# A change to a kernel

A Trainium2 kernel in raw Bass. Each change is traced through the code before it is run; then its result is given, and at the end why.

## The inputs

From the reference program:

~~~python
D_MODEL = 1024
BATCH = 1
SEQ = 256
DEPTH = 2
DEC_BATCH = 1
DEC_SEQ = 64
PAST_LEN = 512
CHUNK = 64
POOL_WINDOWS = (2, 4, 8, 16)
N_POOL_GROUPS = len(POOL_WINDOWS)
POOL_GW = D_MODEL // N_POOL_GROUPS
POOL_BUF = max(POOL_WINDOWS) - 1
WINDOW = 128
N_BACK = WINDOW // CHUNK
HEAD_DIM = 64
N_HEADS = D_MODEL // HEAD_DIM
N_KV_HEADS = 4
GROUP = N_HEADS // N_KV_HEADS
D_FF = 7 * D_MODEL // 2
N_EXPERTS = 8
TOP_K = 2
PLE_DIM = 256
EPS = 1e-6
N_A = DEPTH // 2
N_B = DEPTH - N_A
N_DENSE = (DEPTH + 1) // 2
N_MOE = DEPTH // 2
NEG = -1e30
kernel_name = 'yoco_pool_swa_sink_stream_step'
_drawn_inputs = setup_inputs
def setup_inputs(seed: int = 0) -> dict:
    key = jax.random.key(seed)
    ks = iter(jax.random.split(key, 40))
    f32 = jnp.float32
    def nrm(shape, scale=1.0):
        return jax.random.normal(next(ks), shape, f32) * scale
    kv_buf = _kv_buf_len()
    kvw = N_KV_HEADS * HEAD_DIM
    qw = N_HEADS * HEAD_DIM
    return {
        'x_prompt': nrm((BATCH, SEQ, D_MODEL)),
        'x_sample': nrm((DEC_BATCH, DEC_SEQ, D_MODEL)),
        'state_pool': nrm((N_A, DEC_BATCH, POOL_BUF, D_MODEL)),
        'cache_k': nrm((DEC_BATCH, kv_buf, N_KV_HEADS, HEAD_DIM)),
        'cache_v': nrm((DEC_BATCH, kv_buf, N_KV_HEADS, HEAD_DIM)),
        'p_prompt': nrm((DEPTH, BATCH, SEQ, PLE_DIM)),
        'p_sample': nrm((DEPTH, DEC_BATCH, DEC_SEQ, PLE_DIM)),
        'g_mix': 1.0 + nrm((DEPTH, D_MODEL), 0.05),
        'g_ffn': 1.0 + nrm((DEPTH, D_MODEL), 0.05),
        'g_ple': 1.0 + nrm((DEPTH, D_MODEL), 0.05),
        'g_kv': 1.0 + nrm((D_MODEL,), 0.05),
        'g_final': 1.0 + nrm((D_MODEL,), 0.05),
        'w_pool': nrm((N_A, N_POOL_GROUPS, POOL_GW, POOL_GW), POOL_GW ** -0.5),
        'pool_scale': 1.0 + nrm((N_A, D_MODEL), 0.1),
        'w_q': nrm((N_B, D_MODEL, qw), D_MODEL ** -0.5),
        'b_q': nrm((N_B, qw), 0.02),
        'w_k': nrm((D_MODEL, kvw), D_MODEL ** -0.5),
        'b_k': nrm((kvw,), 0.02),
        'w_v': nrm((D_MODEL, kvw), D_MODEL ** -0.5),
        'b_v': nrm((kvw,), 0.02),
        'w_o': nrm((N_B, qw, D_MODEL), qw ** -0.5),
        'sinks': nrm((N_B, N_HEADS), 0.5),
        'w1_dense': nrm((N_DENSE, D_MODEL, D_FF), D_MODEL ** -0.5),
        'w3_dense': nrm((N_DENSE, D_MODEL, D_FF), D_MODEL ** -0.5),
        'w2_dense': nrm((N_DENSE, D_FF, D_MODEL), D_FF ** -0.5),
        'w_router': nrm((N_MOE, D_MODEL, N_EXPERTS), D_MODEL ** -0.5),
        'b_router': nrm((N_MOE, N_EXPERTS), 0.01),
        'w1_moe': nrm((N_MOE, N_EXPERTS, D_MODEL, D_FF), D_MODEL ** -0.5),
        'w3_moe': nrm((N_MOE, N_EXPERTS, D_MODEL, D_FF), D_MODEL ** -0.5),
        'w2_moe': nrm((N_MOE, N_EXPERTS, D_FF, D_MODEL), D_FF ** -0.5),
        'w_ple_proj': nrm((DEPTH, PLE_DIM, D_MODEL), PLE_DIM ** -0.5),
        'w_ple_gate': nrm((DEPTH, D_MODEL, D_MODEL), D_MODEL ** -0.5),
    }
def setup_inputs(seed=0):
    import zlib
    import numpy as np
    out = dict(_drawn_inputs(seed))
    spreads = {}
    factors = {'g_ple': 2.957, 'b_q': 8.0, 'b_k': 3.053, 'sinks': 34.518, 'b_router': 4.858, 'b_v': 2.674}
    for name, (base, spread) in spreads.items():
        noise = np.random.default_rng([zlib.crc32(name.encode()), seed]).standard_normal(out[name].shape)
        drawn = base * np.exp(spread * noise) if base else spread * noise
        out[name] = __import__('jax').numpy.asarray(drawn.astype(out[name].dtype))
    for name, factor in factors.items():
        out[name] = (out[name] * factor).astype(out[name].dtype)
    return out
~~~

## The kernel

This version passes the check below. Parts that the changes do not touch are left out, as marked.

~~~python
import concourse.bass as bass
from concourse import mybir
from contextlib import ExitStack
F32 = mybir.dt.float32
F32R = mybir.dt.float32r
BF16 = mybir.dt.bfloat16
I32 = mybir.dt.int32
U32 = mybir.dt.uint32
ALU = mybir.AluOpType
ACT = mybir.ActivationFunctionType
AX = mybir.AxisListType
P = 128
D, TP, TS = 1024, 256, 64
T = TP + TS
KC = D // P
FF = 3584
FC = FF // P
NE = 8
# ... lines 19 to 24 left out
G_MIX0, G_FFN0, G_PLE0, G_KV, G_MIX1, G_FFN1, G_PLE1, G_FIN, POOL_SC, B_Q, B_K, B_V = range(12)
NVEC = 12
# ... lines 27 to 35 left out
Q_O = Q_Q + 4
Q_EMB = Q_O + 4
# ... lines 38 to 55 left out
def build(nc, A):
    ctx = ExitStack()
    with ctx:
        def sb(name, shape, dt=F32):
            return ctx.enter_context(nc.sbuf_tensor("s_" + name, shape, dt))
        def sem(name):
            return ctx.enter_context(nc.semaphore(name))
        PS = ctx.enter_context(nc.psum_tensor("PS", [P, 8, 512], F32))
# ... lines 64 to 67 left out
        G = sb("G", [P, FC * T])
        xT = sb("xT", [P, KC, T])
        hT = sb("hT", [P, KC, T])
        sq = sb("sq", [P, KC * T])
        pT = sb("pT", [P, 2 * T])
        vec = sb("vec", [P, NVEC, KC])
# ... lines 74 to 76 left out
        eps = sb("eps", [P, 1])
        ones = sb("ones", [P, P])
# ... lines 79 to 83 left out
        wr = sb("wr", [P, KC, NE])
        br = sb("br", [P, NE])
        lgT = sb("lgT", [NE, T])
        stdc, rsc = sb("stdc", [P, 3]), sb("rsc", [P, 3])
# ... lines 88 to 109 left out
        y_dram = nc.dram_tensor("y_dram", (T + P, D), F32, kind="Internal").ap()
        rows_dram = nc.dram_tensor("rows_dram", (T, D), F32, kind="Internal").ap()
# ... lines 112 to 119 left out
        xrows, hrows = view(G, 0, 3 * D, 3), view(G, 3 * D, 3 * D, 3)
        gB = view(G, 6 * D, D)
        steady, first = view(G, 7 * D, 4 * BAND, 4), view(G, 7 * D + 4 * BAND, 4 * BAND, 4)
        tail, head = view(G, 7 * D + 8 * BAND, 4 * TS, 4), view(G, 7 * D + 8 * BAND + 4 * TS, 16)
# ... lines 124 to 131 left out
        xw, yrows = view(G, 4 * T, KC * T, KC), view(G, 12 * T, 3 * D, 3)
        def squared(k):
            return sq3 if k < 5 else hT
        NKEY = TP + 128 + TS
# ... lines 136 to 143 left out
        hrow = view(G, pb0, 3 * D, 3)
        xrow = view(G, FC * T - D, D)
        yrow = view(G, pb0 - 640, D)
        yback = view(G, FC * T - 4 * D, 3 * D, 3)
# ... lines 148 to 151 left out
        x_loaded = [sem("x_loaded0"), sem("x_loaded1")]
        rows_loaded = [sem(f"rows_loaded{t}") for t in range(3)]
        g_loaded, ssq_ready, std3_ready, hrows_ready = sem("g_loaded"), sem("ssq_ready"), sem("std3_ready"), sem("hrows_ready")
        built, inv_ready, head_ready, bands, band_done = sem("built"), sem("inv_ready"), sem("head_ready"), sem("bands"), sem("band_done")
        vec_loaded, small_loaded, hist_loaded, p_loaded, cache_loaded = (sem(n) for n in (
            "vec_loaded", "small_loaded", "hist_loaded", "p_loaded", "cache_loaded"))
        raw_loaded = [sem(f"raw_loaded{s}") for s in range(NRAW)]
        pool_stored, kv_stored, y_stored = sem("pool_stored"), sem("kv_stored"), sem("y_stored")
        hi_ready, lo_ready, unit_done = sem("hi_ready"), sem("lo_ready"), sem("unit_done")
        slots_freed = sem("slots_freed")
# ... lines 162 to 167 stand in the diff
        silu_done, gu_ready, gh_ready, gl_ready = sem("silu_done"), sem("gu_ready"), sem("gh_ready"), sem("gl_ready")
        eple_ready, sig_ready = sem("eple_ready"), sem("sig_ready")
        k_ready, vT_ready, vt_done, v_ready, q_ready = (sem(n) for n in ("k_ready", "vT_ready", "vt_done", "v_ready", "q_ready"))
        masked, crossed = sem("masked"), sem("crossed")
        score_done, max_ready, exp_done, p_ready = sem("score_done"), sem("max_ready"), sem("exp_done"), sem("p_ready")
        pT_done, pT_ready, pv_done, oh_ready, ol_ready = sem("pT_done"), sem("pT_ready"), sem("pv_done"), sem("oh_ready"), sem("ol_ready")
        lgT_done, lgT_ready = sem("lgT_done"), sem("lgT_ready")
        lg_done, top_ready, gexp_ready, sel_ready, pos_done, routed = (sem(n) for n in (
            "lg_done", "top_ready", "gexp_ready", "sel_ready", "pos_done", "routed"))
        hrow_done, hrow_ready = sem("hrow_done"), sem("hrow_ready")
        ixs_ready, ixn_ready, empty_ready = sem("ixs_ready"), sem("ixn_ready"), sem("empty_ready")
        rows_stored, xrow_loaded, ix_ready, sn_ready, fetch_begun = sem("rows_stored"), sem("xrow_loaded"), sem("ix_ready"), sem("sn_ready"), sem("fetch_begun")
        msilu_done, gum_ready, t_done, th_ready, tl_ready = (sem(n) for n in ("msilu_done", "gum_ready", "t_done", "th_ready", "tl_ready"))
        P_ready, gath_done, xh_ready, xl_ready, slots_done, gs_ready = (sem(n) for n in (
            "P_ready", "gath_done", "xh_ready", "xl_ready", "slots_done", "gs_ready"))
        y_ready, y_summed, y_back, yT_done, y_added, stepped = (sem(n) for n in (
            "y_ready", "y_summed", "y_back", "yT_done", "y_added", "stepped"))
        number_ready, number_done, number_taken = sem("number_ready"), sem("number_done"), sem("number_taken")
        rs_ready, yfirst_ready, ysecond_ready = sem("rs_ready"), sem("yfirst_ready"), sem("ysecond_ready")
        PT_ready, yh_ready, yl_ready, scat_done, gate_ready, gpart_ready = (sem(n) for n in (
# ... lines 188 to 190 left out
        def _(sp):
# ... lines 192 to 203 left out
            for t in range(3):
                r = TS if t == 2 else P
# ... lines 206 to 210 left out
            sp.dma_start(vec[:, :, :], A["vec"]).then_inc(vec_loaded, 16)
            trunk(Q_UP + 1)
            for c in (0, 4):
                sp.dma_start(xT[:, c:c + 4, :], A["xT"][:, c * T:c * T + 4 * T].rearrange("p (k t) -> p k t", k=4)).then_inc(x_loaded[c // 4], 16)
# ... lines 215 to 218 left out
            sp.dma_start(wr[:, :, :], A["w_router"].rearrange("(k p) n -> p k n", p=P)).then_inc(small_loaded, 16)
# ... lines 220 to 244 left out
            for half in range(2):
                for t in range(3):
                    r = TS if t == 2 else P
                    o = 512 * half
                    sp.wait_ge(hrow_ready, 3 * half + t + 1)
# ... lines 250 to 278 left out
        def _(pool):
            pool.memset(ones[:, :], 1.0).then_inc(consts, 1)
            pool.memset(eps[:, :], EPS).then_inc(consts, 1)
            pool.iota(iota_i[:, :], pattern=[[1, 16]], base=1, channel_multiplier=0).then_inc(consts, 1)
            pool.dma_start(hrows[TS:TS + HIST, 2, :], A["hist"]).then_inc(hist_loaded, 16)
# ... lines 284 to 319 left out
            pool.memset(valid[TS:P, 2, :], 0.0).then_inc(consts, 1)
# ... lines 321 to 324 left out
            pool.dma_start(A["pool_sample"], hrows[TS - HIST:TS, 2, :]).then_inc(pool_stored, 16)
# ... lines 326 to 358 left out
        def _(act):
            act.sem_inc(sq_ready, KC)
            act.sem_inc(std_ready, 1)
            act.sem_inc(silu_done, 2)
            act.sem_inc(y_ready, 2)
            def hi(q, r=0):
# ... lines 365 to 367 left out
                for o in (0, UNIT // 2):
                    nc.scalar.activation(Sh[:, q % NSPL, o:o + UNIT // 2], raw[:, q % NRAW, o:o + UNIT // 2], ACT.Copy).then_inc(hi_ready, 1)
            tables = [0]
            def table(f):
                tables[0] += 1
                nc.scalar.activation(spare[:, tables[0]:tables[0] + 1], eps[:, :], f)
            def squares(k, c0, c1):
                for c in range(c0, c1):
                    act.wait_ge(x_ready, KC * (k - 1) + c + 1)
                    nc.scalar.activation(squared(k)[:, c, :], xT[:, c, :], ACT.Square).then_inc(sq_ready, 1)
            def root(k):
                act.wait_ge(stat_done, k + 1)
                nc.scalar.activation(std[:, :], PS[:, STATB[k], 0:T], ACT.Sqrt, bias=eps[:, :], scale=1.0 / D).then_inc(std_ready, 1)
            def root_columns(k):
                act.wait_ge(stat_done, k + 1)
                nc.scalar.activation(stdc[:, 0:2], PS[:, STATB[k], 0:2], ACT.Sqrt, bias=eps[:, :], scale=1.0 / D)
                nc.scalar.activation(stdc[0:TS, 2:3], PS[0:TS, STATB[k], 2:3], ACT.Sqrt, bias=eps[0:TS, :], scale=1.0 / D).then_inc(std_ready, 1)
            def weighted(g, k, c0, c1):
                out = hT if k == 4 else xw
                for c in range(c0, c1):
                    act.wait_ge(x_ready, KC * (k - 1) + c + 1)
                    nc.scalar.activation(out[:, c, :], xT[:, c, :], ACT.Copy, scale=vec[:, g, c:c + 1]).then_inc(h_ready, 1)
            def high_g(s, g, k, c0=0, c1=KC):
                for c in range(c0, c1):
                    act.wait_ge(x_ready, KC * (k - 1) + (c | (k == 1)) + 1)
                    nc.scalar.activation(operand(Ah, s, c), xT[:, c, :], ACT.Copy, scale=vec[:, g, c:c + 1]).then_inc(hh_ready, 1)
            act.wait_ge(consts, 2)
            table(ACT.Sqrt)
            for t in range(3):
                r = TS if t == 2 else P
                act.wait_ge(rows_loaded[t], 16)
                nc.scalar.activation(sq[0:r, D * (t % 2):D * (t % 2) + D], xrows[0:r, t, :], ACT.Square, accum_out=ssq[0:r, t:t + 1]).then_inc(ssq_ready, 1)
                act.wait_ge(ssq_ready, t + 1)
                nc.scalar.activation(std3[0:r, t:t + 1], ssq[0:r, t:t + 1], ACT.Sqrt, bias=eps[0:r, :], scale=1.0 / D).then_inc(std3_ready, 1)
            hi(0)
            for c in range(KC):
                act.wait_ge(band_done, c + 1)
                nc.scalar.activation(Ah3[:, c, :], PS[:, c, 0:T], ACT.Copy).then_inc(hh_ready, 1)
# ... lines 406 to 409 left out
            squares(1, 0, KC)
# ... lines 411 to 416 left out
            def high_gu(d, src):
                o = GUOFF[d]
                nc.scalar.activation(view(Ah, o, 2 * T), src, ACT.Copy).then_inc(gh_ready, 1)
# ... lines 420 to 445 left out
            table(ACT.Sqrt)
            act.wait_ge(p_loaded, 16)
            nc.scalar.activation(view(Ah, PA[0], 2 * T), pT[:, :], ACT.Copy).then_inc(ph_ready, 1)
            def embedding(layer, q, n):
                if n < KC - 1:
                    act.wait_ge(part_done, 7 * (15 + layer) + n + 1)
                else:
                    act.wait_ge(unit_done, q + 1)
                c = ORDS[layer][n]
                nc.scalar.activation(ep3s[layer][:, c, :], PS[:, EBANK[n] if layer else c, 0:T], ACT.Copy).then_inc(eple_ready, 1)
            def gate_phase(layer, k, s, g, q, r, ahead):
                for c in range(KC):
                    high_g(s, g, k, c, c + 1)
                    if not layer:
                        embedding(0, q, c)
                if ahead:
                    hi(q + 2, r)
                squares(k, 0, KC)
                table(ACT.Sqrt)
                if ahead:
                    hi(q + 3, r)
# ... lines 467 to 487 stand in the diff
                        act.wait_ge(hrow_done, 7 + t)
                        nc.scalar.activation(yrows[0:r, t, 0:512], PS[0:r, t, :], ACT.Copy, scale=rsc[0:r, t:t + 1]).then_inc(yfirst_ready, 1)
            gate_phase(0, 2, 2, G_PLE0, Q_PROJ, 0, True)
            act.wait_ge(unit_done, Q_PROJ + 5)
            high_g(3, G_KV, 3, 3, KC)
            squares(3, 0, KC)
            table(ACT.Sqrt)
# ... lines 495 to 506 left out
            for a in range(2):
                nc.scalar.activation(kTt[:, a, 0:TP], hT[:, a, 0:TP], ACT.Identity, bias=vec[:, B_K, a:a + 1])
                nc.scalar.activation(kTt[:, a, TP + 128:NKEY], hT[:, a, TP:T], ACT.Identity,
                                     bias=vec[:, B_K, a:a + 1]).then_inc(k_ready, 1)
            act.wait_ge(kvs_ready, 2)
            for a in range(2):
                nc.scalar.activation(vT[:, a, :], hT[:, 2 + a, :], ACT.Identity, bias=vec[:, B_V, a:a + 1]).then_inc(vT_ready, 1)
            hi(Q_V + 3)
            act.wait_ge(p_loaded, 32)
            nc.scalar.activation(view(Ah, PA[1], 2 * T), pT[:, :], ACT.Copy).then_inc(ph_ready, 1)
            def query(u):
                act.wait_ge(qs_ready, u + 1)
                for c in (2 * u, 2 * u + 1):
                    nc.scalar.activation(qT[:, c, :], hT[:, 4 + 2 * (u % 2) + c % 2, :], ACT.Identity, bias=vec[:, B_Q, c:c + 1]).then_inc(q_ready, 1)
                if u < 3:
                    hi(Q_Q + u + 3)
            def exps(j):
# ... lines 524 to 528 left out
                for h in range(2):
                    nc.scalar.activation(pp[:, b0 + h, 0:256], PS[:, b0 + h, 0:256], ACT.Exp, scale=0.125,
                                         bias=neg[:, h:h + 1], accum_out=acc[:, h:h + 1])
                    nc.scalar.activation(pp[:, b0 + h, 256:384], PS[:, b0 + h, 256:384], ACT.Exp, scale=0.125,
                                         bias=neg[:, 2 + h:3 + h], accum_out=acc[:, 2 + h:3 + h])
                nc.scalar.activation(psm[:, j % 2, 0:192].rearrange("p (b n) -> p b n", b=2), PS[:, b0:b0 + 2, 384:480], ACT.Exp,
                                     scale=0.125, bias=neg[:, 4:5], accum_out=acc[:, 4:5])
                nc.scalar.activation(st[:, o + 20:o + 25], st[:, o + 10:o + 15], ACT.Exp).then_inc(exp_done, 1)
            def high_o(j):
                act.wait_ge(pv_done, j + 1)
                nc.scalar.activation(Ah3[:, j, :], PS[:, PVBANK[j % 2], 0:T], ACT.Copy).then_inc(oh_ready, 1)
            table(ACT.Exp)
# ... lines 541 to 546 left out
            for j in range(KC):
                if 1 <= j < KC - 1:
                    exps(j + 1)
                for n in range(2):
                    act.wait_ge(pT_done, 2 * j + n + 1)
                    nc.scalar.activation(pTr[:, 2 * (j % 2) + n, :], PS[:, 5 + n, :], ACT.Copy).then_inc(pT_ready, 1)
                if j:
                    high_o(j - 1)
            high_o(KC - 1)
            hi(Q_O + 2)
            table(ACT.Sqrt)
            hi(Q_O + 3)
            for u in range(4):
                for c in (2 * u, 2 * u + 1):
                    squares(4, c, c + 1)
# ... lines 562 to 578 stand in the diff
            embedding(1, Q_EMB, 1)
            table(ACT.Silu)
            def high_x(hf, count):
                act.wait_ge(gath_done, count)
                nc.scalar.activation(view(Ah, 512 * hf, 512), PS[:, 1 + 3 * hf, :], ACT.Copy).then_inc(xh_ready, 1)
            hi(Q_O + 6)
            for n in range(2, KC):
                embedding(1, Q_EMB, n)
# ... lines 587 to 591 left out
            def turn(at, last):
                def high_t(b):
                    act.wait_ge(t_done, at(NBK) + (b + 1))
                    nc.scalar.activation(view(Ah, 1024 + 512 * (b % 2), 512), PS[:, 0, :], ACT.Copy).then_inc(th_ready, 1)
                for n in range(NU):
# ... lines 597 to 607 left out
                    if n == NU - 1:
# ... lines 609 to 612 left out
                        for hf in range(2):
                            if last:
                                nc.scalar.activation(view(ysh, 512 * hf, 512), PS[:, 6 + hf, :], ACT.Copy, scale=gs[:, 0:1]).then_inc(yh_ready, 1)
                            else:
                                nc.scalar.activation(yrow[:, 512 * hf:512 * hf + 512], PS[:, 6 + hf, :], ACT.Copy,
                                                     scale=gs[:, 0:1]).then_inc(y_ready, 1)
# ... lines 619 to 625 left out
        def _(pe):
            def mm(out, w, m, start, stop, **kw):
                return nc.tensor.matmul(out, w, m, start=start, stop=stop, **kw)
            def mm3(out, wh, wl, xh, xl, start, stop, **kw):
                mm(out, wh, xh, start, False, **kw)
                mm(out, wh, xl, False, False, **kw)
                return mm(out, wl, xh, False, stop, **kw)
# ... lines 633 to 641 left out
            def norm(k):
                pe.wait_ge(sum_ready, k)
                mm(PS[:, STATB[k], 0:T], ones[:, :], squared(k)[:, 0, :], True, True).then_inc(stat_done, 1)
            def norm_columns(k):
                pe.wait_ge(sum_ready, k)
                for t in range(3):
                    r = TS if t == 2 else P
                    last = mm(PS[0:r, STATB[k], t:t + 1], squared(k)[:, 0, P * t:P * t + r], ones[:, 0:1], True, True)
                last.then_inc(stat_done, 1)
            def banded(t, c):
                g, r = c // 2, TS + HIST if t == 2 else P
                o, n, w = ((0, BAND, first), (P, P, steady), (TP, TS, tail))[t]
                return mm(PS[:, c, o:o + n], hrows[0:r, t, P * c:P * c + P], w[0:r, g, 0:n], t == 0, t == 2, skip_group_check=True)
            pe.sem_inc(stat_done, 1)
# ... lines 656 to 680 left out
            def up_unit(j, r=0):
# ... lines 682 to 684 left out
                if own:
                    if j % 2:
                        pe.wait_ge(std_ready, 2)
# ... lines 688 to 705 left out
            def first_units():
# ... lines 707 to 712 left out
                pe.wait_ge(x_ready, 2)
# ... lines 714 to 717 left out
                pe.wait_ge(x_ready, 4)
# ... lines 719 to 751 left out
            def embed(layer, q, ns):
                wh, wl = unit(q, 2)
                pe.wait_ge(pl_ready, layer + 1)
                pAh, pAl = (view(x, PA[layer], 2 * T, 2) for x in (Ah, Al))
                for n in ns:
                    c = ORDS[layer][n]
                    bank = EBANK[n] if layer else c
                    if not layer:
                        pe.wait_ge(x_ready, KC + n + 1)
                    elif n < 6:
                        pe.wait_ge(hrow_ready, n + 1)
                    elif n == 7:
                        pe.wait_ge(eple_ready, KC + 2)
                    for i in range(2):
                        last = mm3(PS[:, bank, 0:T], wh[:, i, P * c:P * c + P], wl[:, i, P * c:P * c + P], pAh[:, i, :], pAl[:, i, :], i == 0, i == 1)
                    last.then_inc(unit_done if n == KC - 1 else part_done, 1)
            def gate_phase(layer, k, s, q, r):
                order = ORDS[layer]
                if not layer:
                    embed(layer, q, range(KC))
                for u in range(4):
                    wh, wl = unit(q + 1 + u, KC, r)
                    for f in range(2):
                        c = 2 * u + f
                        if c == 3:
                            pe.wait_ge(eple_ready, KC * layer + order.index(7) + 1)
                            norm(k)
                        if c == 7:
                            pe.wait_ge(std_ready, k + 1)
                        pe.wait_ge(eple_ready, KC * layer + order.index(c) + 1)
                        dense(PS[:, c, 0:T], wh, wl, f, Ah3, Al3, (hl_ready, KC * s)).then_inc(unit_done if f else half_done, 1)
                if layer:
                    def turned(t, c, bank):
                        r = TS if t == 2 else P
                        return nc.tensor.transpose(PS[0:r, bank, P * (c % 4):P * (c % 4) + P], xw[:, c, P * t:P * t + r], ident[:, :])
                    pe.wait_ge(h_ready, KC + 4)
                    for t in range(3):
# ... lines 789 to 802 stand in the diff
            chunk_by_chunk(Q_K, (0, 2), 3, kv_left)
            pe.wait_ge(gsc_ready, KC)
            norm(3)
            def scores(j):
                a, b0 = j // 4, 2 * (j % 2)
                def part(b, half, c0, cols, q0, keys):
                    o = 64 * b
                    return mm(PS[64 * half:64 * half + 64, b0 + b, c0:c0 + cols], qT[o:o + 64, j, q0:q0 + 64],
                              kTt[o:o + 64, a, keys:keys + cols], True, True, skip_group_check=True)
                def sample(b, half):
                    o = 64 * b
                    return mm(PS[o:o + 64, b0 + half, 384:480], qT[o:o + 64, j, TP:T],
                              kTt[o:o + 64, a, TP + 96 * half:TP + 96 * half + 96], True, True, skip_group_check=True)
# ... lines 816 to 829 left out
            for u in range(4):
# ... lines 831 to 837 left out
                if u == 1:
                    pe.wait_ge(std_ready, 4)
# ... lines 840 to 844 left out
                if u == 1:
                    pe.wait_ge(vT_ready, 2)
                    for t in range(3):
                        n = TS if t == 2 else P
# ... lines 849 to 863 left out
            def outputs(j):
# ... lines 865 to 868 left out
                for step in range(5):
                    for b in range(2):
                        o, h, bank = 64 * b, 2 * (j % 2) + b, PVBANK[j % 2]
                        vc = slice(64 * (2 * a + b), 64 * (2 * a + b) + 64)
                        if step < 2:
                            mm(PS[o:o + 64, bank, P:2 * P], vv[:, step, vc], pTr[:, h, P * step:P * step + P], step == 0, step == 1, skip_group_check=True)
                        elif step == 2:
                            mm(PS[o:o + 64, bank, 0:P], vv[:, 0, vc], pTr[:, h, 2 * P:3 * P], True, True, skip_group_check=True)
                        elif step == 3:
                            mm(PS[o:o + 64, bank, TP:T], vv[:, 3, vc], pTr[:, 2 * (j % 2), 384 + o:384 + o + 64], True, False, skip_group_check=True)
                        else:
                            last = mm(PS[o:o + 64, bank, TP:T], vv[0:64, 2, vc], pTr[0:64, 2 * (j % 2) + 1, 384 + o:384 + o + 64], False, True, skip_group_check=True)
                last.then_inc(pv_done, 1)
            for j in range(KC):
                if j < KC - 2:
                    pe.wait_ge(q_ready, j + 3)
                    pe.wait_ge(exp_done, j + 1)
                    scores(j + 2)
                transposed(j)
# ... lines 888 to 895 stand in the diff
                    last.then_inc(hrow_done, 1)
            for u in range(4):
                wh, wl = unit(Q_O + u, KC)
                if u >= 2:
                    pe.wait_ge(x_ready, 3 * KC + 2 * u - 2)
                for f in range(2):
                    dense(PS[:, 2 * (u % 2) + f, 0:T], wh, wl, f, Ah3, Al3, (ol_ready, 0)).then_inc(unit_done if f else half_done, 1)
            pe.wait_ge(h_ready, 4)
# ... lines 904 to 927 stand in the diff
                    for c in range(4):
                        last = nc.tensor.transpose(PS[:, 1 + 3 * hf, P * c:P * c + P], xrow[:, 512 * hf + P * c:512 * hf + P * c + P], ident[:, :])
                    last.then_inc(gath_done, 1)
            def slot_info():
# ... lines 932 to 943 stand in the diff
            pe.wait_ge(sn_ready, 1)
            gather(1)
            pe.wait_ge(eple_ready, KC + 8)
            pe.wait_ge(routed, 1)
            m = pe.value_load(extra[0:1, 0:1], min_val=0, max_val=2)
            def turn(at, last):
                def up(kind, b, h):
# ... lines 951 to 981 left out
                def earlier(c):
# ... lines 983 to 986 left out
                    for t in range(3):
                        r = TS if t == 2 else P
# ... lines 989 to 1013 left out
            for c in range(KC):
# ... lines 1015 to 1017 left out
                mm(PS[:, c, 0:T], ysh[:, o], PT[:, :], True, False)
                mm(PS[:, c, 0:T], ysl[:, o], PT[:, :], False, True).then_inc(scat_done, 1)
            gate_phase(1, 5, 5, Q_MOE + NU - 1, end)
        @block.vector
        def _(v):
# ... lines 1023 to 1027 left out
            def lo(q, r=0):
                for half in range(2):
                    v.wait_ge(hi_ready, r * (2 * NRAW) + (2 * q + half + 1))
                    o = half * (UNIT // 2)
# ... lines 1032 to 1036 left out
            def norm(k):
                v.wait_ge(std_ready, k + 1)
                link(nc.vector.reciprocal(rstd[:, :], std[:, :]))
            def low_g(s, g, c):
                v.wait_ge(hh_ready, KC * s + c + 1)
                nc.vector.scalar_tensor_tensor(out=operand(Al, s, c), in0=xT[:, c, :], scalar=vec[:, g, c:c + 1], in1=operand(Ah, s, c).bitcast(F32),
                                               op0=ALU.mult, op1=ALU.subtract).then_inc(hl_ready, 1)
            def tree(k):
                v.wait_ge(sq_ready, KC * k + KC)
                q3 = squared(k)
# ... lines 1047 to 1056 stand in the diff
            v.sem_inc(gu_ready, 2)
            v.sem_inc(tl_ready, 1)
            v.sem_inc(gum_ready, 1)
            v.wait_ge(consts, 3)
            link(nc.vector.tensor_copy(st[:, 0:16], iota_i[:, :]))
            nc.vector.reciprocal(inv[:, :], st[:, 0:16]).then_inc(inv_ready, 1)
            v.wait_ge(head_ready, 1)
            link(nc.vector.tensor_tensor(head, head, ident[:, 0:16], ALU.subtract))
            def band(g, w):
# ... lines 1066 to 1068 left out
                nc.vector.tensor_copy(tail[0:TS, g, :], steady[0:TS, g, 0:TS])
                nc.vector.tensor_copy(tail[TS:TS + HIST, g, :], steady[TS:TS + HIST, g, BAND - TS:BAND]).then_inc(bands, 1)
            def normed(t):
                r = TS if t == 2 else P
# ... lines 1073 to 1075 left out
                nc.vector.scalar_tensor_tensor(out=hrows[0:r, t, :], in0=xrows[0:r, t, :], scalar=rs[0:r, t:t + 1], in1=gB[0:r, :],
                                               op0=ALU.mult, op1=ALU.mult).then_inc(hrows_ready, 1)
# ... lines 1078 to 1090 left out
            for c in range(KC):
# ... lines 1092 to 1101 left out
                nc.vector.scalar_tensor_tensor(out=xT[:, c, :], in0=PS[:, c, 0:T], scalar=vec[:, POOL_SC, c:c + 1],
                                               in1=xT[:, c, :], op0=ALU.mult, op1=ALU.add).then_inc(x_ready, 1)
# ... lines 1104 to 1110 left out
            def glu_dense(r, b, out):
                bank = 6 if isinstance(r, int) and r == 0 and b == 1 else 2
                v.wait_ge(silu_done, r * 6 + (2 * b + 4))
                nc.vector.tensor_tensor(sg, sg, rstd2, ALU.mult).then_inc(sgr_ready, 1)
                v.wait_ge(sgr_ready, r * 3 + (b + 1))
                v.wait_ge(unit_done, r * 6 + (Q_UP + 2 * b + 2))
                nc.vector.tensor_tensor(out, sg, PS[:, bank:bank + 2, 0:T], ALU.mult).then_inc(gu_ready, 2)
            def gate_scaled(r, b):
# ... lines 1119 to 1121 left out
                nc.vector.tensor_tensor(gmt, PS[:, bank:bank + 2, 0:T], rstd2, ALU.mult).then_inc(gm_ready, 1)
# ... lines 1123 to 1156 left out
            for c in range(KC):
# ... lines 1158 to 1161 left out
                nc.vector.tensor_tensor(xT[:, c, :], xT[:, c, :], PS[:, (c + 4) % 8, 0:T], ALU.add).then_inc(x_ready, 1)
                if c:
                    low_g(2, G_PLE0, c - 1)
            low_g(2, G_PLE0, KC - 1)
            def gate_phase(layer, k, s, g, q, r, ahead):
                if ahead:
                    lo(q + 2, r)
                tree(k)
                if ahead:
# ... lines 1171 to 1176 stand in the diff
                        else:
                            v.wait_ge(half_done, 12 * layer + c // 2 + 1)
                        nc.vector.tensor_tensor(sig[:, c % 2, :], PS[:, c, 0:T], rstd[:, :], ALU.mult).then_inc(gsc_ready, 1)
                    if c:
                        d = c - 1
                        v.wait_ge(eple_ready, KC * layer + ORDS[layer].index(d) + 1)
                        v.wait_ge(sig_ready, KC * layer + d + 1)
                        link(nc.vector.tensor_tensor(gtm[:, d % 2, :], sig[:, d % 2, :], ep3s[layer][:, d, :], ALU.mult))
                        nc.vector.tensor_tensor(xT[:, d, :], xT[:, d, :], gtm[:, d % 2, :], ALU.add).then_inc(x_ready, 1)
                    if c == 2:
                        lo(q + 4, r)
                    if ahead and c in (4, 6):
# ... lines 1189 to 1195 stand in the diff
                low_g(3, G_KV, c)
            tree(3)
            lo(Q_GATE + 6)
            for c in range(KC):
                low_g(4, G_MIX1, c)
            norm(3)
            for a in range(2):
                nc.vector.tensor_tensor(hT[:, 2 * a:2 * a + 2, :], PS[:, 2 * a:2 * a + 2, 0:T], rstd2, ALU.mult).then_inc(kvs_ready, 1)
# ... lines 1204 to 1207 left out
            def query_scaled(u):
# ... lines 1209 to 1211 left out
                nc.vector.tensor_tensor(hT[:, 4 + 2 * (u % 2):6 + 2 * (u % 2), :], PS[:, QBANK[u]:QBANK[u] + 2, 0:T], rstd2,
                                        ALU.mult).then_inc(qs_ready, 1)
# ... lines 1214 to 1220 left out
            nc.vector.tensor_copy(vv[0:TS, 2, :], PS[0:TS, 1, 0:256]).then_inc(v_ready, 1)
# ... lines 1222 to 1232 left out
            def maxima(j):
# ... lines 1234 to 1239 left out
                link(nc.vector.scalar_tensor_tensor(out=mx, in0=mx, scalar=0.125, in1=sinks[:, 5 * j:5 * j + 5], op0=ALU.mult, op1=ALU.max))
                nc.vector.tensor_scalar(neg, mx, -1.0, None, ALU.mult)
                nc.vector.tensor_tensor(ds_, sinks[:, 5 * j:5 * j + 5], mx, ALU.subtract).then_inc(max_ready, 1)
            def probabilities(j):
# ... lines 1244 to 1248 left out
                nc.vector.tensor_scalar(psm[:, j % 2, 0:192], psm[:, j % 2, 0:192], acc[:, 4:5], None, ALU.mult)
                for h in range(2):
                    nc.vector.tensor_scalar(pp[:, b0 + h, 0:256], pp[:, b0 + h, 0:256], acc[:, h:h + 1], None, ALU.mult)
                    nc.vector.tensor_scalar(pp[:, b0 + h, 256:384], pp[:, b0 + h, 256:384], acc[:, 2 + h:3 + h], None, ALU.mult).then_inc(p_ready, 1)
# ... lines 1253 to 1268 left out
            for u in range(4):
                for c in (2 * u, 2 * u + 1):
# ... lines 1271 to 1274 left out
                    nc.vector.tensor_tensor(xT[:, c, :], xT[:, c, :], PS[:, c % 4, 0:T], ALU.add).then_inc(x_ready, 1)
                    if c >= 2:
                        added(4, c - 1)
# ... lines 1278 to 1280 left out
            v.wait_ge(std_ready, 5)
# ... lines 1282 to 1305 left out
            nc.vector.tensor_tensor(sel[:, :, :], eq[:, :, :], valid[:, :, :], ALU.mult).then_inc(sel_ready, 1)
# ... lines 1307 to 1327 left out
            def place_slots(count):
                nc.vector.scalar_tensor_tensor(out=empty[:, :], in0=sn[:, 0:1], scalar=0.0, in1=slot[:, :],
                                               op0=ALU.is_ge, op1=ALU.mult).then_inc(empty_ready, 1)
# ... lines 1331 to 1342 left out
            link(nc.vector.tensor_tensor(rt[:, :, 1], rt[:, :, 1], rt[:, :, 0], ALU.mult))
            nc.vector.tensor_tensor(gate[:, :, :], gate[:, :, :], column(0), ALU.mult)
            link(nc.vector.tensor_tensor(oh[:, :, :], oh[:, :, :], column(1), ALU.mult))
# ... lines 1346 to 1369 left out
            def turn(at, last, following=None):
# ... lines 1371 to 1374 left out
                for n in range(NU):
                    kind, b = SEQ[n // 2]
                    if n % 2 and kind == "u":
                        v.wait_ge(msilu_done, at(NBK) + (b + 1))
                        v.wait_ge(unit_done, at(NU) + (Q_MOE + n + 1))
                        nc.vector.tensor_tensor(gum[:, b % 2, :], sgm[:, b % 2, :], PS[:, 3 + 2 * (b % 2), :], ALU.mult).then_inc(gum_ready, 1)
                    if n % 2 == 0 and kind == "u" and b:
                        low_t(b - 1)
                    if last:
                        if n == 0:
                            nc.vector.tensor_scalar(PT[:, :], iota[:, :], -float(T), sn[:, 0:1], ALU.add, ALU.is_equal).then_inc(PT_ready, 1)
                        if n % 2 == 0 and 0 <= n - NBACK < 2 * KC:
                            c = (n - NBACK) // 2
                            v.wait_ge(yT_done, c + 1)
                            nc.vector.tensor_tensor(xT[:, c, :], xT[:, c, :], PS[:, 1, 0:T], ALU.add).then_inc(y_added, 1)
# ... lines 1390 to 1405 left out
                    if n == NU - 1:
                        if last:
                            for hf in range(2):
                                v.wait_ge(yh_ready, hf + 1)
                                nc.vector.scalar_tensor_tensor(out=view(ysl, 512 * hf, 512), in0=PS[:, 6 + hf, :], scalar=gs[:, 0:1],
                                                               in1=view(ysh, 512 * hf, 512).bitcast(F32),
                                                               op0=ALU.mult, op1=ALU.subtract).then_inc(yl_ready, 1)
# ... lines 1413 to 1418 left out
                turn(lambda k: i * k, False, (i + 1) % NE)
            turn(lambda k: m * (NE * k) + (NE - 1) * k, True)
            for c in range(KC):
                v.wait_ge(scat_done, c + 1)
                nc.vector.tensor_tensor(xT[:, c, :], xT[:, c, :], PS[:, c, 0:T], ALU.add).then_inc(x_ready, 1)
                if c:
                    low_g(5, G_PLE1, c - 1)
# ... lines 1426 to 1433 stand in the diff
            v.sem_inc(rs_ready, 1)
            for t in range(3):
                r = TS if t == 2 else P
                v.wait_ge(hrow_done, 10 + t)
                nc.vector.tensor_scalar(yrows[0:r, t, 512:D], PS[0:r, 3 + t, :], rsc[0:r, t:t + 1], None, ALU.mult).then_inc(ysecond_ready, 1)
def kernel(**inputs):
    import numpy as np
# ... lines 1441 to 1459 left out
    def rows(w, n):
        return w.reshape(n, -1, P, w.shape[1]).transpose(0, 2, 1, 3).reshape(n, P, UNIT)
    def columns(w, u):
        return rows(w[:, 256 * u:256 * u + 256], 1)
    wq = a["w_q"][0].reshape(D, 16, 64)[:, heads].reshape(D, D)
    wo = a["w_o"][0].reshape(16, 64, D)[heads].reshape(D, D)
    moe = np.empty((NE, NU, P, UNIT), a["w1_moe"].dtype)
    for n in range(NU):
        kind, b = SEQ[n // 2]
        h = n % 2
        if kind == "d":
            o = 512 * b + 256 * h
            moe[:, n] = rows(a["w2_moe"][0][:, o:o + 256].reshape(NE * 256, D), NE)
        else:
            w = a["w1_moe" if kind == "g" else "w3_moe"][0][:, 512 * h:512 * h + 512, 512 * b:512 * b + 512]
            moe[:, n] = rows(w.reshape(NE * 512, 512), NE)
    ins = {
        "x_rows": np.concatenate([a["x_prompt"][0], a["x_sample"][0]], 0),
        "g_rows": np.broadcast_to(a["g_mix"][0], (P, D)),
        "xT": np.concatenate([a["x_prompt"][0], a["x_sample"][0]], 0).T.reshape(KC, P, T).transpose(1, 0, 2).reshape(P, KC * T),
        "pT": np.concatenate([a["p_prompt"][:, 0], a["p_sample"][:, 0]], 1).transpose(0, 2, 1),
        "hist": a["state_pool"][0, 0],
        "vec": np.stack(vecs, 1),
# ... lines 1483 to 1486 left out
        "w_trunk": np.concatenate(
            [rows(a["w_pool"][0].reshape(D, 256), 1)]
            + [columns(a[w][0], u) for u in range(NUP) for w in ("w1_dense", "w3_dense")]
            + [rows(a["w2_dense"][0], NUP), rows(a["w_ple_proj"][0], 1)] + [columns(a["w_ple_gate"][0], u) for u in range(4)]
            + [rows(a["w_k"], 1), rows(a["w_v"], 1)] + [columns(wq, u) for u in range(4)] + [columns(wo, u) for u in range(4)]
            + [rows(a["w_ple_proj"][1], 1)] + [columns(a["w_ple_gate"][1], u) for u in range(4)], 0),
        "w_moe": moe.reshape(NE * NU, P, UNIT), "w_router": a["w_router"][0],
    }
    outs = {"y": (T, D), "pool_prompt": (HIST, D), "pool_sample": (HIST, D), "kT_prompt": (256, 128), "kT_sample": (256, 128),
# ... lines 1496 to 1512 left out
~~~

## The check

Each version is built for the chip and then run in the instruction-level simulator with its race detector on. The run must end, and the outputs must be finite and agree with the reference within bounds. A version can fail by a data race, a semaphore race, a deadlock, NaN or inf, wrong values, a read of memory that it has not written, or a refusal by the build. The simulator fills memory that was never written with NaN and refuses most reads of bytes that still belong to an earlier tile.

## Change 1, to the kernel above

~~~diff
--- before.py
+++ after.py
@@ -162,6 +162,7 @@
         half_done, part_done, kv_left = sem("half_done"), sem("part_done"), sem("kv_left")
         consts, chain = sem("consts"), sem("chain")
         sq_ready, stat_done, std_ready, x_ready = sem("sq_ready"), sem("stat_done"), sem("std_ready"), sem("x_ready")
+        last_square, last_weighted = sem("last_square"), sem("last_weighted")
         sum_ready, sgr_ready, gm_ready, gsc_ready, kvs_ready, qs_ready = (sem(n) for n in ("sum_ready", "sgr_ready", "gm_ready", "gsc_ready", "kvs_ready", "qs_ready"))
         h_ready, hh_ready, hl_ready = sem("h_ready"), sem("hh_ready"), sem("hl_ready")
         ph_ready, pl_ready = sem("ph_ready"), sem("pl_ready")
@@ -467,21 +468,24 @@
                 hi(q + 4, r)
                 root(k)
                 for c in range(KC):
+                    if layer and c == KC - 1:
+                        squares(k + 1, c - 2, c - 1)
+                        weighted(G_FIN, k + 1, c - 2, c - 1)
                     act.wait_ge(gsc_ready, KC * layer + c + 1)
                     nc.scalar.activation(sig[:, c % 2, :], sig[:, c % 2, :], ACT.Sigmoid).then_inc(sig_ready, 1)
                     if ahead and c in (3, 5):
                         hi(q + 5 + (c - 3) // 2, r)
                     if ahead and c >= 5:
                         high_g(3, G_KV, 3, c - 5, c - 4)
-                    if layer and c >= 2:
+                    if layer and 2 <= c < KC - 1:
                         squares(k + 1, c - 2, c - 1)
                         weighted(G_FIN, k + 1, c - 2, c - 1)
                 if layer:
-                    for c in (KC - 2, KC - 1):
-                        squares(k + 1, c, c + 1)
-                        weighted(G_FIN, k + 1, c, c + 1)
+                    squares(k + 1, KC - 2, KC - 1)
                     table(ACT.Sqrt)
-                    root_columns(k + 1)
+                    act.wait_ge(stat_done, k + 2)
+                    nc.scalar.activation(stdc[:, 0:2], PS[:, 6:8, 0], ACT.Sqrt, bias=eps[:, :], scale=1.0 / D)
+                    nc.scalar.activation(stdc[0:TS, 2:3], PS[0:TS, 6, 1:2], ACT.Sqrt, bias=eps[0:TS, :], scale=1.0 / D).then_inc(std_ready, 1)
                     act.wait_ge(rs_ready, 2)
                     for t in range(3):
                         r = TS if t == 2 else P
@@ -562,17 +566,18 @@
                     weighted(G_FFN1, 4, c, c + 1)
                 if u < 2:
                     hi(Q_O + u + 4)
-            act.wait_ge(lgT_done, 1)
-            nc.scalar.activation(lgT[:, :], PS[0:NE, 1, 0:T], ACT.Copy).then_inc(lgT_ready, 1)
             root_columns(4)
             act.wait_ge(rs_ready, 1)
             for n in range(6):
                 half, t = n // 3, n % 3
                 r = TS if t == 2 else P
+                if n == 3:
+                    table(ACT.Exp)
+                    act.wait_ge(lgT_done, 1)
+                    nc.scalar.activation(lgT[:, :], PS[0:NE, 1, 0:T], ACT.Copy).then_inc(lgT_ready, 1)
                 act.wait_ge(hrow_done, n + 1)
                 nc.scalar.activation(hrow[0:r, t, 512 * half:512 * half + 512], PS[0:r, EBANK[n], :], ACT.Copy,
                                      scale=rsc[0:r, t:t + 1]).then_inc(hrow_ready, 1)
-            table(ACT.Exp)
             act.wait_ge(top_ready, 1)
             nc.scalar.activation(rt[:, :, 1], rt[:, :, 0], ACT.Exp).then_inc(gexp_ready, 1)
             embedding(1, Q_EMB, 0)
@@ -789,14 +794,29 @@
                         for c in range(4):
                             last = turned(t, c, t)
                         last.then_inc(hrow_done, 1)
-                    pe.wait_ge(h_ready, KC + 7)
+                    pe.wait_ge(h_ready, KC + 6)
                     for t in range(3):
-                        for c in range(4, 7):
+                        for c in (4, 5):
                             turned(t, c, 3 + t)
+                    def summed(t, c, start, stop):
+                        r = TS if t == 2 else P
+                        return mm(PS[0:r, 6 + t % 2, t // 2:t // 2 + 1], squared(k + 1)[:, c, P * t:P * t + r], ones[:, 0:1], start, stop)
                     pe.wait_ge(gsc_ready, KC * 2)
-                    norm_columns(k + 1)
-                    pe.wait_ge(h_ready, KC + 8)
+                    pe.wait_ge(sum_ready, k + 1)
+                    for t in range(2):
+                        summed(t, 0, True, False)
+                    pe.wait_ge(sq_ready, KC * (k + 1) + KC - 1)
+                    for t in range(2):
+                        summed(t, KC - 2, False, False)
+                    pe.wait_ge(last_square, 1)
+                    for t in range(2):
+                        summed(t, KC - 1, False, True)
+                    summed(2, 0, True, False)
+                    summed(2, KC - 2, False, False)
+                    summed(2, KC - 1, False, True).then_inc(stat_done, 1)
+                    pe.wait_ge(last_weighted, 2)
                     for t in range(3):
+                        turned(t, 6, 3 + t)
                         turned(t, 7, 3 + t).then_inc(hrow_done, 1)
             gate_phase(0, 2, 2, Q_PROJ, 0)
             pe.wait_ge(gsc_ready, 4)
@@ -888,8 +908,8 @@
                 if j:
                     outputs(j - 1)
             outputs(KC - 1)
-            def rows(half):
-                for t in range(3):
+            def rows(half, blocks=(0, 1, 2)):
+                for t in blocks:
                     r = TS if t == 2 else P
                     for q in range(4):
                         last = nc.tensor.transpose(PS[0:r, EBANK[3 * half + t], P * q:P * q + P], hT[:, 4 * half + q, P * t:P * t + r], ident[:, :])
@@ -904,24 +924,28 @@
             rows(0)
             pe.wait_ge(small_loaded, 48)
             pe.wait_ge(h_ready, 6)
-            for k in range(KC):
-                if k >= 6:
-                    pe.wait_ge(h_ready, k + 1)
-                last = mm(PS[0:NE, 1, 0:T], wr[:, k, :], hT[:, k, :], k == 0, k == KC - 1)
+            def logits(k):
+                return mm(PS[0:NE, 1, 0:T], wr[:, k, :], hT[:, k, :], k == 0, k == KC - 1)
+            logits(0)
+            norm_columns(4)
+            for k in range(1, KC):
+                last = logits(k)
             last.then_inc(lgT_done, 1)
-            norm_columns(4)
+            rows(1, (0,))
             pe.wait_ge(lgT_ready, 1)
             for t in range(3):
                 r = TS if t == 2 else P
                 last = nc.tensor.transpose(PS[0:r, 1, NE * t:NE * t + NE], lgT[:, P * t:P * t + r], ident[0:NE, 0:NE])
             last.then_inc(lg_done, 1)
-            rows(1)
+            rows(1, (1, 2))
+            embed(1, Q_EMB, range(1))
             pe.wait_ge(sel_ready, 1)
             for t in range(4):
                 for i in range(min(t, 2) + 1):
                     w = trib if i == t else onesb
                     last = mm(PS[:, 1, 8 * t:8 * t + 8], w[:, :], sel[:, i, :], i == 0, i == min(t, 2))
             last.then_inc(pos_done, 1)
+            embed(1, Q_EMB, range(1, 2))
             def gather(count):
                 pe.wait_ge(xrow_loaded, count * 16)
                 for hf in range(2):
@@ -932,12 +956,11 @@
                 for t in range(3):
                     last = mm(PS[:, 1, 0:5], Pm[:, t, :], tg[:, t, :], t == 0, t == 2)
                 last.then_inc(slots_done, 1)
-            embed(1, Q_EMB, range(1))
             pe.wait_ge(number_ready, 1)
             for t in range(3):
                 last = mm(PS[:, 1, 0:2], Pm[:, t, :], tg[:, t, 0:2], t == 0, t == 2)
             last.then_inc(number_done, 1)
-            embed(1, Q_EMB, range(1, KC))
+            embed(1, Q_EMB, range(2, KC))
             pe.wait_ge(P_ready, 1)
             slot_info()
             pe.wait_ge(eple_ready, KC + 1)
@@ -1047,10 +1070,10 @@
                 for n in (4, 2):
                     link(nc.vector.tensor_tensor(q3[:, 0:n, :], q3[:, 0:n, :], q3[:, n:2 * n, :], ALU.add))
                 nc.vector.tensor_tensor(q3[:, 0, :], q3[:, 0, :], q3[:, 1, :], ALU.add).then_inc(sum_ready, 1)
-            def added(k, c):
+            def added(k, c, last=KC - 1):
                 v.wait_ge(sq_ready, KC * k + c + 1)
                 ins = nc.vector.tensor_tensor(squared(k)[:, 0, :], squared(k)[:, 0, :], squared(k)[:, c, :], ALU.add)
-                if c < KC - 1:
+                if c < last:
                     link(ins)
                 else:
                     ins.then_inc(sum_ready, 1)
@@ -1171,6 +1194,9 @@
                     lo(q + 3, r)
                 norm(k)
                 for c in range(KC + 1):
+                    if layer and c == KC - 1:
+                        added(k + 1, 4, 5)
+                        added(k + 1, 5, 5)
                     if c < KC:
                         if c % 2:
                             v.wait_ge(unit_done, r * NRAW + (q + 2 + c // 2))
@@ -1189,7 +1215,7 @@
                         lo(q + 5 + (c - 4) // 2, r)
                     if ahead and c >= 6:
                         low_g(3, G_KV, c - 6)
-                    if layer and c >= 4:
+                    if layer and 4 <= c < KC - 1:
                         added(k + 1, c - 3)
             gate_phase(0, 2, 2, G_PLE0, Q_PROJ, 0, True)
             for c in range(3, KC):
@@ -1426,8 +1452,10 @@
             low_g(5, G_PLE1, KC - 1)
             lo(Q_MOE + NU - 1 + NSPL, m * (NE * RND) + (NE - 1) * RND)
             gate_phase(1, 5, 5, G_PLE1, Q_MOE + NU - 1, m * (NE * RND) + (NE - 1) * RND, False)
-            added(6, KC - 2)
-            added(6, KC - 1)
+            v.wait_ge(x_ready, 6 * KC)
+            nc.vector.tensor_tensor(squared(6)[:, KC - 1, :], xT[:, KC - 1, :], xT[:, KC - 1, :], ALU.mult).then_inc(last_square, 1)
+            for c in (KC - 2, KC - 1):
+                nc.vector.tensor_scalar(xw[:, c, :], xT[:, c, :], vec[:, G_FIN, c:c + 1], None, ALU.mult).then_inc(last_weighted, 1)
             v.wait_ge(std_ready, 7)
             nc.vector.reciprocal(rsc[:, 0:2], stdc[:, 0:2])
             link(nc.vector.reciprocal(rsc[0:TS, 2:3], stdc[0:TS, 2:3]))
~~~

### Trace

1. The diff in order, without judgement.
   - New semaphores `last_square` and `last_weighted`.
   - ACT `gate_phase`, layer 1: chunk 5's square and weighting move ahead of the `gsc_ready` wait of c=7. ACT squares chunk 6 only, weights neither 6 nor 7, and reads `PS[:, 6:8, 0]` and `PS[0:TS, 6, 1:2]`.
   - ACT router part: the `lgT` copy and `table(ACT.Exp)` move to n == 3 of the row loop.
   - PE gate tail: sums go to banks 6 and 7 through `summed`, and transposes of chunk 6 come later.
   - PE `rows` takes blocks.
   - PE logits: `norm_columns(4)` goes after `logits(0)`, the per-chunk `h_ready` waits go, and `rows(1)` is split.
   - PE `embed(1, ...)` is split at 0, 1, and 2..7.
   - DVE `added` takes `last`, its layer 1 calls move, and DVE does square 7 and weights 6 and 7.

2. ACT at layer 1, k=5. At c=2, `squares(6, 0, 1)` waits for `x_ready` 41; at c=6, `squares(6, 4, 5)` waits for 45. At c=7, chunk 5 waits for 46, before `gsc_ready` 16. Could this circle with DVE? DVE's trip c=6 adds d=5, which brings `x_ready` to 46. DVE's trip c=7 then waits for `sq_ready` 48+5=53 and 54. ACT gives 54 with chunk 5, needing only `x_ready` 46. No cycle.

3. `sum_ready`: trips 4, 5, 6 call `added(6, 1..3)` with last=7, so each links. Trip 7 calls `added(6, 4, 5)`, a link, and `added(6, 5, 5)`, which increments `sum_ready` to 6. PE waits for k+1 = 6. Chunks 0..5 are then in chunk 0, and PE adds 6 and 7, so the sum is complete.

4. PE sums. `gsc_ready` 16 means that DVE has read banks 6 and 7. `sq_ready` 55 covers ACT's square of chunk 6, and `last_square` 1 covers DVE's square of chunk 7. Do the groups spoil one another? t=0 is in bank 6 column 0 and t=1 in bank 7 column 0. Block t=2 starts in bank 6 column 1 only after t=0 has ended. By the Trainium skill's PSUM page, `start` clears bits and not data, so column 0 keeps its finished sum. `.then_inc(stat_done, 1)` stands on the last matmul, and matmuls complete in order. ACT waits for `stat_done` 7 and reads a [128, 2] view into `stdc[:, 0:2]`, which matches.

5. DVE's new writes. `squared(6)` is `hT`; chunk 7 is written after `x_ready` 48, the condition under which ACT wrote it before. `xw[:, 6..7]` was also written after `x_ready` 47 and 48. PE takes chunks 4 and 5 after `h_ready` 14, and 6 and 7 after `last_weighted` 2. The chunk 6 and 7 transposes go to disjoint columns of banks 3 to 5, and DVE reads those only after `hrow_done` 10+t. `hrow_done` reaches 9, then 12 as before. All operands are float32 and in SBUF, legal for DVE.

6. Router part, progress. ACT takes n=0..2 from `rows(0)`, then waits for `lgT_done`, copies, and waits for `hrow_done` 4. PE gives `lgT_done`, then `rows(1, (0,))`, before it waits for `lgT_ready`. Blocks 1 and 2 follow `lg_done`. `root_columns(4)` needs `stat_done` 5, which `norm_columns(4)` gives without ACT's copy. No wait closes a cycle.

7. Does the middle `norm_columns(4)` clear the open logits group in bank 1? `STATB` is left out. Before the change, PE wrote that bank while ACT could read bank 1 for `lgT`, an unordered collision if they were one bank. That version passes, so STATB[4] is not 1, and the group survives.

8. Logits input. The removed lines were `if k >= 6: pe.wait_ge(h_ready, k + 1)`, so chunk 6 waited for 7 and chunk 7 for 8. The new PE stream has `pe.wait_ge(h_ready, 6)`, then `logits(0)`, then `norm_columns(4)` with its single `pe.wait_ge(sum_ready, k)`, then `logits(1)` to `logits(7)`. Does `sum_ready` 4 cover `weighted` of chunks 6 and 7?
   - ACT's loop body is `squares(4, c, c + 1)` then `weighted(G_FFN1, 4, c, c + 1)`. The tail on ACT is square 6, weight 6, square 7 (`sq_ready` 40), weight 7 (`h_ready` 8).
   - `added(4, 7)` on DVE waits for `sq_ready` 40 and increments `sum_ready` to 4. Weight 6 is ahead of square 7 in ACT's strict FIFO. Weight 7 is behind square 7, and nothing in the printed chain waits for it.
   - So `logits(7)` reads `hT[:, 7, :]` while ACT may be writing it. `rows(1, (0,))` reads the same chunk with no wait between.
   - The DVE lines 1278 to 1280 that finish this sum are left out; the printed `added` waits only for `sq_ready`.

9. Could another wait cover weight 7? `lgT_ready` comes after it on ACT but PE waits for that after both `logits(7)` and `rows(1, (0,))`. Blocks 1 and 2 are thus safe, and the first two readers are not. The old `h_ready` 8 wait had also covered the old `rows(1)`.

10. Embedding split. n=0 needs `hrow_ready` 1 and n=1 needs 2, both given by ACT before it waits for `top_ready`. `part_done` increments keep their order, so the embedding counts still match.

11. The gate tail and the progress of all queues close. What remains is step 8: a write of `hT[:, 7, :]` by ACT and reads by PE with nothing ordering them. It exists on every schedule as a missing edge, whether or not timing makes the values wrong. The forecast is that the race detector reports it first.

Verdict before the run: it fails with a data race (chance of passing: 8 in 100).

### Result

The version failed with a data race.

~~~text
RaceCondition: Single-core race (core 0)
READ(s_hT) without proper synchronization with prior op WRITE(s_hT) which is Activation instruction #349, but this READ is only synchronized with Activation instructions through #348.
Prior Instruction I-1819 : ACT Activation wait:S[x_ready]>=32 out=[dt.float32@s_hT_set+2240:[[2560, 128], [1, 320]]] in=[dt.float32@s_xT_set+2240:[[2560, 128], [1, 320]], 0, dt.float32@s_vec_set+47:[[96, 128], [1, 1]], 0] func=ActivationFunctionType.Copy  update:S[h_ready]++1
Current Instruction I-5354 :  PE Matmult out=[dt.float32@PS_set+512:[[4096, 8], [1, 320]]] in=[dt.float32@s_hT_set+2240:[[2560, 128], [1, 320]], dt.float32@s_wr_set+56:[[64, 128], [1, 8]]] start_tensor_calc=False stop_tensor_calc=True tile_size=(128, 32) tile_position=(0, 0)  update:S[lgT_done]++1
~~~

## Trying a fix

Step 8 found this fault: ACT #349 is the `G_FFN1` weighting of chunk 7 (`x_ready` 32), which raises `h_ready` to 8; PE's `logits(7)`, updating `lgT_done`, is ordered only through #348. PE needs `h_ready` `KC` before it, which also covers `rows(1, (0,))`.

~~~diff
--- before.py
+++ after.py
@@ -929,4 +929,5 @@
             logits(0)
             norm_columns(4)
+            pe.wait_ge(h_ready, KC)
             for k in range(1, KC):
                 last = logits(k)
~~~

The eighth `h_ready` increment is the weighting of chunk 7, so `logits(7)` and block 0 of `rows(1)` follow it. ACT reaches that weighting before `root_columns(4)` and before its `lgT_done` wait, so no cycle forms. The moved column sums and early transposes keep their place. The remaining risk is a fault hidden behind the first: the left-out `STATB` bank inside the open logits group, or the new sums in banks 6 and 7. Chance of passing: 87 in 100.

The patched version passed the check.

The run confirms that the missing edge was the fault and that the wait, which ACT can always give, closes no cycle; the patched version was not run on a chip. The patch cures the fault. It gives up an overlap: `logits(1)` to `logits(6)` now also wait for the weighting of chunk 7, which among the logits only `logits(7)` needs. The same wait covers `rows(1, (0,))`, so no other printed place needs mending; no run tested the gate tail's hunks alone.

## Why change 1 failed

The rule comes from the message: a read must be ordered after the prior write, and a semaphore orders only the work ahead of its increment. Before the change, `pe.wait_ge(h_ready, k + 1)` in the logits loop protected the last chunks.

The Trainium skill's architecture page says that engines run in parallel and that unsynchronised access to the same memory is a real hazard. A chip is therefore exposed to stale values (not run).

The trace in hindsight. Step 8 decided the case and holds.

Step 7 rested on the left-out `STATB` and inferred its value from the earlier pass. The patched version, which keeps `norm_columns(4)` between `logits(0)` and `logits(1)`, agrees with it in the simulator. Step 8 also noted left-out lines 1278 to 1280; the message settles that they add no ordering for that chunk's weighting.

Step 9's reader `rows(1, (0,))` is not named by the message. In the patched version it follows the new wait on PE's queue, so that doubt closes too. The passing run found no fault in the gate tail of steps 2 to 5.

To carry over. When a per-chunk wait is dropped because a later semaphore seems to imply it, find the last producer instruction that this semaphore covers, and check whether the write being read, here the last chunk's, is issued before or after it.
